# A change to a kernel

A Trainium2 kernel in Tile for eight cores. Each change is traced through the code before it is run; then its result is given, and at the end why.

## The inputs

From the reference program:

~~~python
D_MODEL = 1024
BATCH = 1
SEQ = 128
DEPTH = 1
DEC_BATCH = 1
DEC_SEQ = 256
PAST_LEN = 128
GRID_W = 64
N_HEADS = 8
HEAD_DIM = 64
V_DIM = 2 * HEAD_DIM
AXIS_DIM = HEAD_DIM // 2
ROPE_THETA = 10000.0
N_FOURIER_GROUPS = 4
FOURIER_GROUP = D_MODEL // N_FOURIER_GROUPS
D_FF = 2816
N_EXPERTS = 8
TOP_K = 2
Q_BLOCK = 128
EPS = 1e-6
SUBLN_EPS = 1e-5
N_MOD = 6
LAMBDA_INIT_0 = 0.8 - 0.6 * math.exp(-0.3 * 0)
kernel_name = "hybrid_diffattn_fnet_prefix_diffusion_step"
F32 = jnp.float32
_drawn_inputs = setup_float32
def setup_float32(seed: int = 0) -> dict:
    key = jax.random.key(0)
    ks = iter(jax.random.split(key, 40))
    nrm = lambda shape, s: jax.random.normal(next(ks), shape, F32) * s
    gain = lambda n: 1.0 + 0.02 * jax.random.normal(next(ks), (n,), F32)
    d = D_MODEL
    inv_d = d ** -0.5
    return {
        "x_prompt": nrm((BATCH, SEQ, d), 1.0),
        "x_sample": nrm((DEC_BATCH, DEC_SEQ, d), 1.0),
        "c": nrm((DEC_BATCH, d), 1.0),
        "cache_k_0": nrm((DEC_BATCH, PAST_LEN, N_HEADS, 2 * HEAD_DIM), 1.0),
        "cache_v_0": nrm((DEC_BATCH, PAST_LEN, N_HEADS, V_DIM), 1.0),
        "c_ctx": nrm((d,), 1.0),
        "ada_w_0": nrm((d, N_MOD * d), 0.5 * inv_d),
        "ada_b_0": nrm((N_MOD * d,), 0.02),
        "norm1_g_0": gain(d),
        "norm2_g_0": gain(d),
        "w_qkv_0": nrm((d, 3 * N_HEADS * 2 * HEAD_DIM), inv_d),
        "lambda_q1_0": nrm((HEAD_DIM,), 0.1),
        "lambda_k1_0": nrm((HEAD_DIM,), 0.1),
        "lambda_q2_0": nrm((HEAD_DIM,), 0.1),
        "lambda_k2_0": nrm((HEAD_DIM,), 0.1),
        "subln_g_0": gain(V_DIM),
        "w_o_0": nrm((N_HEADS * V_DIM, d), inv_d),
        "w_gu_0": nrm((d, 2 * D_FF), inv_d),
        "w_down_0": nrm((D_FF, d), D_FF ** -0.5),
        "ada_w_1": nrm((d, N_MOD * d), 0.5 * inv_d),
        "ada_b_1": nrm((N_MOD * d,), 0.02),
        "norm1_g_1": gain(d),
        "norm2_g_1": gain(d),
        "w_fourier_1": nrm((d, d), inv_d),
        "w_router_1": nrm((d, N_EXPERTS), inv_d),
        "w_gu_e_1": nrm((N_EXPERTS, d, 2 * D_FF), inv_d),
        "w_down_e_1": nrm((N_EXPERTS, D_FF, d), D_FF ** -0.5),
        "final_norm_g": gain(d),
    }
def setup_float32(seed=0):
    import zlib
    import numpy as np
    out = dict(_drawn_inputs(seed))
    spreads = {}
    factors = {'norm1_g_0': 3.117,
     'norm2_g_0': 5.082,
     'lambda_k1_0': 3.571,
     'lambda_q2_0': 3.299,
     'lambda_k2_0': 4.447,
     'subln_g_0': 8.0,
     'norm1_g_1': 52.994,
     'norm2_g_1': 8.987,
     'final_norm_g': 9.599,
     'cache_k_0': 8.0,
     'cache_v_0': 8.0}
    for name, (base, spread) in spreads.items():
        noise = np.random.default_rng([zlib.crc32(name.encode()), seed]).standard_normal(out[name].shape)
        drawn = base * np.exp(spread * noise) if base else spread * noise
        out[name] = __import__('jax').numpy.asarray(drawn.astype(out[name].dtype))
    for name, factor in factors.items():
        out[name] = (out[name] * factor).astype(out[name].dtype)
    return out
def setup_inputs():
    return {k: jnp.asarray(v).astype(jnp.bfloat16) for k, v in setup_float32(0).items()}
~~~

## The kernel

This version passes the check below. Parts that the changes do not touch are left out, as marked.

~~~python
import math
import numpy as np
import concourse.bass as bass
from concourse import mybir
BF = mybir.dt.bfloat16
F32 = mybir.dt.float32
F16 = mybir.dt.float16
U32 = mybir.dt.uint32
I32 = mybir.dt.int32
AF = mybir.ActivationFunctionType
ALU = mybir.AluOpType
AX = mybir.AxisListType
GROUPS = [list(range(8))]
NOSYNC = mybir.DependencyInfo(mybir.DependencyClass.NoSync, mybir.DependencyReason.DATA)
SYNC = mybir.DependencyInfo(mybir.DependencyClass.Sync, mybir.DependencyReason.DATA)
STREAMS = ((0, 0, 128), (1, 128, 384))
FF = ((0, 128), (128, 256), (256, 352))
def input_shard_spec():
    C = ("core_a", "core_b", "hbm")
    return {
        "c": (None, C),
        "c_ctx": (C,),
# ... lines 23 to 30 left out
def _tables():
    rows = 4
    row = np.repeat(np.arange(rows), 64).astype(np.float64)
    col = np.tile(np.arange(64), rows).astype(np.float64)
# ... lines 35 to 38 left out
    rope = np.stack([np.tile(cos, 4), np.tile(sin, 4)], 1).reshape(2, 128, 512)
# ... lines 40 to 45 left out
    c128, s128 = np.cos(ang), np.sin(ang)
    sp = lambda a: a.reshape(2, 128, 256).transpose(1, 0, 2).reshape(128, 512)
    ident = np.eye(128)
    upper = np.triu(np.ones((128, 128)), 1)
    tstr = np.zeros((128, 6))
    tstr[:, 0] = 1
    tstr[:, 3] = 1
    tstr[:, 5] = 1
    iota = np.tile(np.arange(1.0, 129.0), (128, 1))
    h16 = np.concatenate([ident, np.ones((128, 128)), sp(c256), sp(s256), -sp(s256), c128, -s128, upper, iota, tstr], 1).astype(np.float16)
    sel = np.zeros((128, 2, 128))
    sel[0:2, 0] = 1
    sel[2:4, 1] = 1
    h16 = np.concatenate([h16, sel.reshape(128, 256).astype(np.float16)], 1)
    f32 = np.concatenate([rope, ident, np.ones((128, 128)), np.tile(np.arange(8.0), (128, 3))], 1)
    swap = np.zeros((128, 128))
    swap[np.arange(128), np.arange(128) ^ 16] = 1
    f32 = np.concatenate([f32, np.tile(cos.T, (2, 1)), np.tile(sin.T, (2, 1)), swap], 1).astype(np.float32)
    return h16, f32
def kernel(tc, ins, outs):
    nc = tc.nc
    V, S, G, T = nc.vector, nc.scalar, nc.gpsimd, nc.tensor
    h16_np, f32_np = _tables()
    h16_d = nc.inline_tensor(h16_np, name="tab16")
    f32_d = nc.inline_tensor(f32_np, name="tab32")
    pid = nc.partition_id()
    with tc.sbuf_pool(name="sb", bufs=1) as pool, tc.psum_pool(name="pp", bufs=8) as pp:
        PAR = {mybir.EngineType.PE, mybir.EngineType.Activation, mybir.EngineType.DVE}
        TAGS = {"ada": "W1", "wedA": "W1", "xTb": "W2", "wedB": "W2", "wqkv": "W3", "kvr": "W3", "wedC": "W3",
                "xt": "X1", "oR": "X1", "dr": "X1", "xkr": "X1", "yb": "X1",
                "hh": "X2", "n2r": "X2", "n3r": "X2", "hd": "X2",
                "hl": "X3", "e1r": "X3", "dn": "X3", "cw": "X3", "fr": "X2",
                "wgu": "G4", "weg4": "G4", "wd": "G5", "weg5": "G5", "sq": "weg0", "lamv": "weg1", "lp": "weg2",
                "sWb": "Y2", "wcs": "Y2", "qT": "Y3", "rb2": "Y3", "ab": "Y3", "selt": "Y6", "yr": "Y6", "wf": "Y6", "tabT": "weg3",
                "wo": "Y7", "hg": "Y7", "kT": "Y4", "hid": "Y4", "yo": "Y4",
                "sel5": "Y2", "e0r": "Y8", "lgr": "Y8"}
        def sb(shape, dt, name):
            tag = TAGS.get(name, name)
            return pool.tile(shape, dt, name=name, tag=tag)
        def scr(name, dt=F32):
            return pool.tile([128, 384 if dt == F32 else 768], dt, name=name, tag="f384", bufs=7)
        def ps(name):
            return pp.tile([128, 512], F32, name=name, tag="ps")
        def ps16(name):
            return pp.tile([128, 1024], F16, name=name, tag="ps")
        def psb(name):
            return pp.tile([128, 1024], BF, name=name, tag="ps")
        def after(d, anchor):
            if anchor is not None:
                tc.add_manual_dep(d.ins, anchor.ins.name, SYNC, reason="pace")
        def behind(inst, anchor):
            tc.add_manual_dep(inst.ins, anchor.ins.name, NOSYNC, reason="order")
            return inst
        def warm(n, gate=None, cols=512):
            p = ps("warm")
            lhs = wz[:, 0:128] if gate is None else gate
            for _ in range(n):
                T.matmul(p[:, 0:cols], lhs, wz[:, 0:cols], start=True, stop=True)
# ... lines 104 to 109 left out
        ones = sb([128, 2], BF, "ones")
        V.memset(ones[:], 1.0)
        cT = sb([128, 2], BF, "cT")
        nc.scalar.dma_start(out=cT[:, 0:1], in_=ins["c_ctx"][:].rearrange("(p o) -> p o", o=1))
        nc.scalar.dma_start(out=cT[:, 1:2], in_=ins["c"][:, :].rearrange("o p -> p o"))
        pre = sb([128, 1], F32, "pre")
        S.activation(pre[:], nhalf[:, 0:1], AF.Exp)
        ada_sb = sb([128, 12288], BF, "ada")
        ada0, ada1 = ada_sb[:, 0:6144], ada_sb[:, 6144:12288]
        nc.sync.dma_start(out=ada0[:, 0:2048], in_=ins["ada_w_0"][:, 0:2048])
        th1 = sb([128, 256], F16, "th1")
        nc.sync.dma_start(out=th1[:], in_=h16_d[:, 0:256])
        xt = sb([128, 3, 1024], BF, "xt")
        nc.sync.dma_start(out=xt[:, 0, :], in_=ins["x_prompt"][0])
# ... lines 124 to 132 left out
        def load_qkv(k, anchor):
            after(nc.sync.dma_start(out=wqkv[:, k], in_=wq4[:, k, :, bass.ds(pid * 128, 128)]), anchor)
# ... lines 135 to 138 left out
        def load_small(anchor):
            def go_(o, i):
                after(nc.gpsimd.dma_start(out=o, in_=i), anchor)
            for i, nm in enumerate(("lambda_q1_0", "lambda_k1_0", "lambda_q2_0", "lambda_k2_0")):
                go_(lamv[:, i, :], ins[nm][:].rearrange("(o f) -> o f", o=1).broadcast_to([128, 64]))
            go_(vb[48:96, :], ins["ada_b_1"][:].rearrange("(a b) -> a b", b=128))
            for i, nm in enumerate(("norm2_g_0", "norm1_g_1", "norm2_g_1", "final_norm_g")):
                go_(vg[8 * i + 8:8 * i + 16, :], ins[nm][:].rearrange("(a b) -> a b", b=128))
            go_(vg[40:41, :], ins["subln_g_0"][:].rearrange("(a b) -> a b", a=1))
            go_(wr[:], ins["w_router_1"][:, :].rearrange("(k p) n -> p k n", p=128))
            go_(wro[:], ins["w_router_1"][bass.ds(pid * 128, 128), :])
# ... lines 150 to 155 left out
        TSTR = th2[:, 2048:2054].rearrange("p (t s) -> p t s", t=3)
# ... lines 157 to 160 left out
        wf = sb([128, 2, 4, 128], BF, "wf")
        wfr = ins["w_fourier_1"][:, :].rearrange("(g j p) n -> p j g n", j=2, p=128)
        def load(o, i, anchor):
            after(nc.sync.dma_start(out=o, in_=i), anchor)
        def load_base(anchor):
            load(wo[:], ins["w_o_0"][:, :].rearrange("(k p) n -> p k n", p=128), anchor)
            for h in range(3):
                load(ada1[:, 2048 * h:2048 * h + 2048], ins["ada_w_1"][:, 2048 * h:2048 * h + 2048], anchor)
            load(th2[:], h16_d[:, 256:2310], anchor)
            for j in range(2):
                load(wf[:, j, :, :], wfr[:, j], anchor)
            for u in range(2):
                for h in range(2):
                    load(wgu[:, 4 * h:4 * h + 4, 352 * u:352 * u + 352], wgr[:, 4 * h:4 * h + 4, bass.ds(pid * 352 + 2816 * u, 352)], anchor)
            load(wd[:, 0:2, :], ins["w_down_0"][0:256, :].rearrange("(k p) n -> p k n", p=128), anchor)
            load(wd[0:96, 2, :], ins["w_down_0"][256:352, :], anchor)
        weg = []
        wedt = []
        def wed(f):
            return wedt[0][:, f] if f < 12 else wedt[1][:, f - 12] if f < 18 else wedt[2][:, f - 18]
# ... lines 181 to 183 left out
        def load_experts(n, anchor):
            for _ in range(n):
                if not pieces:
                    return
                p = pieces.pop()
                if isinstance(p, int):
                    if p in (0, 12, 18):
                        h = (0, 12, 18).index(p)
                        wedt.append(sb([128, (12, 6, 4)[h], 1024], BF, ("wedA", "wedB", "wedC")[h]))
                    base = 0 if p < 12 else 12 if p < 18 else 18
                    load(wedt[-1][:, p - base:p - base + 2], edr[:, p:p + 2], anchor)
                else:
                    g, u, k = p
                    lo, hi = 512 * g, min(512 * g + 512, 2816)
                    if g >= len(weg):
                        weg.append(sb([128, 8, 2, hi - lo], BF, f"weg{g}"))
                    load(weg[g][:, 4 * k:4 * k + 4, u, :], egr[:, 4 * k:4 * k + 4, 2816 * u + lo:2816 * u + hi], anchor)
        def exchange(moves):
            with tc.collective(replica_groups=GROUPS, shared_outs=[m[0] for m in moves], sems=len(moves)) as cc:
                for sem, (dst, src, kind, pat) in zip(cc.sems, moves):
                    inc = cc.remote_dma_broadcast_einops(dst, src, remote_sem=sem, **{kind: pat})
                    cc.wait_inc(sem, inc, acquire=[dst])
        def gather(dst, src):
            return (dst, src, "repeat", "R p f -> S p R f")
        def alltoall(dst, src):
            return (dst, src, "rearrange", "R p S f -> S p R f")
        def rsqrt(out, in_):
            n = in_.shape[1]
            return G.tensor_tensor(out=out, in0=in_, in1=nhalf[:, 0:n], op=ALU.pow)
        ec = sb([128, 2], F32, "ec")
        S.activation(ec[:], cT[:], AF.Exp, scale=-1.0)
        V.tensor_scalar(out=ec[:], in0=ec[:], scalar1=1.0, scalar2=None, op0=ALU.add)
        V.reciprocal(ec[:], ec[:])
        sc32 = sb([128, 2], F32, "sc32")
        V.tensor_tensor(out=sc32[:], in0=ec[:], in1=cT[:], op=ALU.mult)
        s4 = sb([128, 2, 2], F16, "s4")
        V.tensor_copy(s4[:, :, 0], sc32[:])
        V.tensor_tensor(out=s4[:, :, 1], in0=sc32[:], in1=s4[:, :, 0], op=ALU.subtract)
        def ada(wt, cols, pt, base):
            for n, c0 in enumerate(cols):
                T.matmul(pt[:, base + 4 * n:base + 4 * n + 4], wt[:, c0:c0 + 128], s4[:].rearrange("p c h -> p (c h)"), start=True, stop=True)
        warm(12)
        pa = ps("pa")
        ada(ada0, [128 * i for i in range(16)], pa, 0)
        e0s = sb([128, 32], F32, "e0s")
        anchor_e0 = V.tensor_reduce(out=e0s[:], in_=pa[:, 0:64].rearrange("p (n h) -> p n h", h=2), op=ALU.add, axis=AX.X)
        e0r = sb([128, 8, 32], F32, "e0r")
        exchange([gather(e0r[:], e0s[:])])
        tf = sb([128, 280], F32, "tf")
        tabT = sb([128, 1192], F32, "tabT")
        selt = sb([4, 768], F16, "selt")
        nc.sync.dma_start(out=selt[:, 0:256], in_=h16_d[0:4, 2310:2566])
        I32T, O32 = tf[:, 0:128], tf[:, 128:256]
        IOTA8 = tf[:, 256:280].rearrange("p (t e) -> p t e", t=3)
        SEL = selt[:, 0:256].rearrange("p (c n) -> p c n", c=2)
        for k in range(1, 8):
            load_qkv(k, anchor_e0)
        nc.sync.dma_start(out=tf[:], in_=f32_d[:, 1024:1304])
        nc.sync.dma_start(out=tabT[:, 0:640], in_=f32_d[:, 1304:1944])
        COST, SINT, SWAP, RST = tabT[:, 0:256], tabT[:, 256:512], tabT[:, 512:640], tabT[:, 640:1152]
        nc.sync.dma_start(out=ada0[:, 2048:4096], in_=ins["ada_w_0"][:, 2048:4096])
        rope = [pool.tile([128, 512], F32, name=f"rope{t}", tag="sgm", bufs=2) for t in range(2)]
        for t in range(2):
            nc.sync.dma_start(out=rope[t][:], in_=f32_d[:, 512 * t:512 * t + 512])
        kc = sb([128, 128], BF, "kc")
        vc = sb([128, 128], BF, "vc")
# ... lines 250 to 255 left out
        IB = sb([128, 128], BF, "IB")
# ... lines 257 to 260 left out
        r0 = sb([128, 3], F32, "r0")
        def x_square(t):
            S.activation(sq[:], xt[:, t, :], AF.Square, accum_out=ss0[:, t:t + 1])
        px = [None] * 3
# ... lines 265 to 272 left out
        def px_copy(fn, t, lo, hi):
            fn(xTb[:, lo:hi, 128 * t:128 * t + 128], px[t][:, 128 * lo:128 * hi].rearrange("p (j n) -> p j n", n=128))
        x_square(0)
        px_copy(S.copy, 0, 0, 8)
        bT1 = sb([128, 56], F32, "bT1")
        V.tensor_copy(bT1[:], pv[:, 0:56])
        px_copy(V.tensor_copy, 1, 0, 8)
        px_copy(V.tensor_copy, 2, 0, 5)
        px_copy(S.copy, 2, 5, 8)
        warm(4, IB[:])
        m0 = tabT[:, 1160:1192].rearrange("p (a b c) -> p a b c", a=2, b=8)
        V.tensor_reduce(out=tabT[:, 1160:1192], in_=e0r[:].rearrange("p r f -> p f r"), op=ALU.add, axis=AX.X)
        V.tensor_tensor(out=tabT[:, 1160:1192].rearrange("p (n c) -> p n c", c=2), in0=tabT[:, 1160:1192].rearrange("p (n c) -> p n c", c=2),
                        in1=bT1[:, 0:16].unsqueeze(2).broadcast_to([128, 16, 2]), op=ALU.add)
        a1 = sb([128, 8, 2], F32, "a1")
        V.scalar_tensor_tensor(out=a1[:], in0=m0[:, 1], scalar=1.0, in1=bT1[:, 48:56].unsqueeze(2).broadcast_to([128, 8, 2]), op0=ALU.add, op1=ALU.mult)
        hh = sb([128, 8, 384], F16, "hh")
        hl = sb([128, 8, 384], F16, "hl")
        pq = [ps(f"pq{t}") for t in range(3)]
        wqf = wqkv[:].rearrange("p k t n -> p k (t n)")
        sh4 = sb([128, 8, 2, 2], F16, "sh4")
        def qkv(j, t):
            T.matmul(pq[t][:, 0:384], hh[:, j, 128 * t:128 * t + 128], wqf[:, j, :], start=(j == 0), stop=False, skip_group_check=True)
            return T.matmul(pq[t][:, 0:256], hl[:, j, 128 * t:128 * t + 128], wqf[:, j, 0:256], start=False, stop=(j == 7), skip_group_check=True)
        def shifts():
            for j in range(8):
                T.matmul(psw0[0:4, 0:256], sh4[:, j].rearrange("p c h -> p (c h)"), wqf[:, j, 128:384], start=(j == 0), stop=(j == 7), skip_group_check=True)
            for i in range(2):
                for j in range(8):
                    T.matmul(psc[:, 4 * i:4 * i + 4], wqf[:, j, 128 * i:128 * i + 128], sh4[:, j].rearrange("p c h -> p (c h)"), start=(j == 0), stop=(j == 7), skip_group_check=True)
        sw0 = selt[:, 256:768].rearrange("p (h n) -> p h n", h=2)
        sWb = sb([128, 2, 256], F32, "sWb")
        sWc = tabT[:, 1152:1156].rearrange("p (i c) -> p i c", i=2)
        sWr = tabT[:, 1156:1160].rearrange("p (i c) -> p i c", i=2)
        bT = sb([128, 96], F32, "bT")
        gT = sb([128, 41], F32, "gT")
        anchor_qkv = None
        for j in range(8):
# ... lines 311 to 315 left out
            for st, lo, hi in STREAMS:
                V.scalar_tensor_tensor(out=hl[:, j, lo:hi], in0=xTb[:, j, lo:hi], scalar=a1[:, j, st:st + 1], in1=hh[:, j, lo:hi], op0=ALU.mult, op1=ALU.subtract)
            if j == 0:
                V.tensor_copy(sh4[:, :, :, 0], m0[:, 0])
                V.tensor_tensor(out=sh4[:, :, :, 1], in0=m0[:, 0], in1=sh4[:, :, :, 0], op=ALU.subtract)
            if j == 6:
                psw0, psc = ps("psw0"), ps("psc")
                shifts()
            for t in range(3):
                last = qkv(j, t)
            anchor_qkv = anchor_qkv or last
            if j == 6:
                x_square(1)
                V.tensor_reduce(out=tabT[:, 1152:1156], in_=psc[:, 0:8].rearrange("p (n h) -> p n h", h=2), op=ALU.add, axis=AX.X)
                S.copy(sw0[:, 0, :], psw0[0:4, 0:256])
                V.tensor_tensor(out=sw0[:, 1, :], in0=psw0[0:4, 0:256], in1=sw0[:, 0, :], op=ALU.subtract)
                psr0 = ps("psr0")
                T.matmul(psr0[:, 0:4], SWAP, tabT[:, 1152:1156], start=True, stop=True)
        load_base(anchor_qkv)
        x_square(2)
        V.tensor_scalar(out=r0[:], in0=ss0[:], scalar1=1.0 / 1024, scalar2=1e-6, op0=ALU.mult, op1=ALU.add)
        rsqrt(r0[:], r0[:])
        V.tensor_copy(tabT[:, 1156:1160], psr0[:, 0:4])
        for i in range(2):
            V.tensor_scalar(out=RST[:, 256 * i:256 * i + 256], in0=COST, scalar1=sWc[:, i, 1:2], scalar2=None, op0=ALU.mult)
            V.scalar_tensor_tensor(out=RST[:, 256 * i:256 * i + 256], in0=SINT, scalar=sWr[:, i, 1:2], in1=RST[:, 256 * i:256 * i + 256], op0=ALU.mult, op1=ALU.add)
        swb = ps("swb")
        for c in range(2):
            for h in range(2):
                T.matmul(swb[:, 256 * c:256 * c + 256], SEL[:, c, :], sw0[:, h, :], start=(h == 0), stop=(h == 1), skip_group_check=True)
        S.copy(sWb[:].rearrange("p c n -> p (c n)"), swb[:])
        pT = ps("pT")
        T.matmul(pT[:], I32T, RST, start=True, stop=False, skip_group_check=True)
        xT = pool.tile([128, 384], F32, name="xT", tag="res", bufs=2)
        G.tensor_copy(xT[:], xTb[:, bass.ds(pid, 1), :].rearrange("p o n -> p (o n)"))
        v16 = sb([128, 3, 128], F16, "v16")
        kv = sb([128, 256], BF, "kv")
        qT = sb([128, 384], F32, "qT")
        kT = sb([128, 512], F32, "kT")
        mx = sb([128, 3, 2], F32, "mx")
        su = sb([128, 3, 2], F32, "su")
        c0 = sb([128, 3, 2], F32, "c0")
        ra = sb([128, 3], F32, "ra")
        orr = sb([128, 3], F32, "orr")
# ... lines 360 to 366 left out
        oT = pool.tile([128, 384], F16, name="oT", tag="s16", bufs=2)
        KR = ((0, 128), (128, 512), (128, 512))
        W = (128, 384, 384)
        u1, u2 = [None] * 3, [None] * 3
        def rope_rot(t):
            u1[t], u2[t] = scr("u1"), scr("u2")
            V.scalar_tensor_tensor(out=u1[t][:, 0:256], in0=pq[t][:, 0:256], scalar=r0[:, t:t + 1], in1=rope[t - 1][:, 0:256], op0=ALU.mult, op1=ALU.mult)
            pv4 = pq[t][:, 0:256].rearrange("p (b h f) -> p b h f", h=2, f=16)
            t24 = u2[t][:, 0:256].rearrange("p (b h f) -> p b h f", h=2, f=16)
            rp4 = rope[t - 1][:, 256:512].rearrange("p (b h f) -> p b h f", h=2, f=16)
            for h in range(2):
                V.scalar_tensor_tensor(out=t24[:, :, h, :], in0=pv4[:, :, 1 - h, :], scalar=r0[:, t:t + 1], in1=rp4[:, :, h, :], op0=ALU.mult, op1=ALU.mult)
        def tr(t):
            for u in (u1[t], u2[t]):
                for i in range(2):
                    T.matmul(pT[:, 256 * i + 128 * t - 128:256 * i + 128 * t], u[:, 128 * i:128 * i + 128], I32T, start=False, stop=(u is u2[t]), skip_group_check=True)
        sps = {}
        def scores(t):
            for m in range(2):
                sps[t, m] = ps("s")[:, 0:W[t]]
            for m in range(2):
                a = T.matmul(sps[t, m], qT[64 * m:64 * m + 64, 128 * t:128 * t + 128], kT[64 * m:64 * m + 64, KR[t][0]:KR[t][1]], start=True, stop=True)
            return a
        def row_max(t):
            for m in range(2):
                V.tensor_reduce(out=mx[:, t, m:m + 1], in_=sps[t, m], op=ALU.max, axis=AX.X)
            V.tensor_scalar(out=mx[:, t, :], in0=mx[:, t, :], scalar1=-0.125, scalar2=None, op0=ALU.mult)
        ee, at, aT, po = {}, {}, {}, {}
        def exps(t):
            for m in range(2):
                ee[t, m] = scr("ee")
                S.activation(ee[t, m][:, 0:W[t]], sps[t, m], AF.Exp, bias=mx[:, t, m:m + 1], scale=0.125, accum_out=su[:, t, m:m + 1])
        def mix(t):
            V.reciprocal(c0[:, t, :], su[:, t, :])
            V.scalar_tensor_tensor(out=ra[:, t:t + 1], in0=su[:, t, 0:1], scalar=c0[:, t, 1:2], in1=nlam[:], op0=ALU.mult, op1=ALU.mult)
            at[t] = pool.tile([128, 384], F16, name="at", tag="at", bufs=2)
            V.scalar_tensor_tensor(out=at[t][:, 0:W[t]], in0=ee[t, 1][:, 0:W[t]], scalar=ra[:, t:t + 1], in1=ee[t, 0][:, 0:W[t]], op0=ALU.mult, op1=ALU.add)
        def at_transpose(t):
            pat = ps16("pat")
            for b in range(W[t] // 128):
                T.transpose(pat[:, 128 * b:128 * b + 128], at[t][:, 128 * b:128 * b + 128], I16)
            aT[t] = pool.tile([128, 384], F16, name="aT", tag="aT", bufs=2)
            S.copy(aT[t][:, 0:W[t]], pat[:, 0:W[t]])
        def av(t):
            po[t] = ps("po")
            vs = [v16[:, 0, :]] if t == 0 else [v16[:, 1, :], v16[:, 2, :], vc[:]]
            for b in range(len(vs)):
                T.matmul(po[t][:, 0:128], aT[t][:, 128 * b:128 * b + 128], vs[b], start=(b == 0), stop=(b == len(vs) - 1))
        def square(t):
            osq = scr("osq")
            S.activation(osq[:, 0:128], po[t][:, 0:128], AF.Square, scale=c0[:, t, 0:1], accum_out=orr[:, t:t + 1])
        qk0 = scr("qk0")
        S.mul(qk0[:, 0:256], pq[0][:, 0:256], r0[:, 0:1])
        rope_rot(1)
        p0 = ps("p0")
        for i in range(2):
            T.transpose(p0[:, 128 * i:128 * i + 128], qk0[:, 128 * i:128 * i + 128], I32T)
        S.activation(qT[:, 0:128], p0[:, 0:128], AF.Identity, bias=sWc[:, 0, 0:1])
        S.activation(kT[:, 0:128], p0[:, 128:256], AF.Identity, bias=sWc[:, 1, 0:1])
        rope_rot(2)
        pkc = psb("pkc")
        T.transpose(pkc[:, 0:128], kc[:], IB[:])
        tr(1)
        S.copy(kT[:, 384:512], pkc[:, 0:128])
        scores(0)
        pv2 = psb("pv2")
        T.transpose(pv2[:, 0:96], vb[:], IB[0:96, 0:96])
        T.transpose(pv2[:, 128:169], vg[:], IB[0:41, 0:41])
        pb2 = ps("pb2")
        ada(ada0, [128 * i for i in range(16, 24)], pb2, 0)
        tr(2)
        V.tensor_copy(qT[:, 128:384], pT[:, 0:256])
        S.copy(kT[:, 128:384], pT[:, 256:512])
        ada(ada0, [128 * i for i in range(24, 48)], pb2, 32)
        scores(1)
        anchor_sc = scores(2)
        load_experts(2, anchor_sc)
        ada(ada1, [128 * i for i in range(48)], pb2, 128)
        V.tensor_tensor(out=lp[:], in0=lamv[:, 0:4:2, :], in1=lamv[:, 1:4:2, :], op=ALU.mult)
        V.tensor_reduce(out=ls[:], in_=lp[:], op=ALU.add, axis=AX.X)
        S.activation(le[:], ls[:], AF.Exp)
        row_max(0)
        V.tensor_tensor(out=nlam[:], in0=le[:, 1:2], in1=le[:, 0:1], op=ALU.subtract)
        V.tensor_scalar(out=nlam[:], in0=nlam[:], scalar1=-0.2, scalar2=None, op0=ALU.add)
        exps(0)
        row_max(1)
        exps(1)
        row_max(2)
        exps(2)
        kv32 = scr("kv32")
        V.scalar_tensor_tensor(out=kv32[:, 0:256], in0=pq[0][:, 128:384], scalar=r0[:, 0:1], in1=sWb[:, 0, :], op0=ALU.mult, op1=ALU.add)
        for t in (1, 2):
            V.scalar_tensor_tensor(out=v16[:, t, :], in0=pq[t][:, 256:384], scalar=r0[:, t:t + 1], in1=sWb[:, 1, 128:256], op0=ALU.mult, op1=ALU.add)
        mix(1)
        at_transpose(1)
        av(1)
        square(1)
        mix(2)
        at_transpose(2)
        mix(0)
        V.tensor_copy(bT[:], pv2[:, 0:96])
        V.tensor_copy(gT[:], pv2[:, 128:169])
        S.copy(v16[:, 0, :], kv32[:, 128:256])
        V.tensor_reduce(out=e1s[:], in_=pb2[:, 0:320].rearrange("p (n h) -> p n h", h=2), op=ALU.add, axis=AX.X)
        exchange([gather(e1r[:], e1s[:])])
        av(2)
        square(2)
        at_transpose(0)
        av(0)
        square(0)
        S.copy(kv[:], kv32[:, 0:256])
        V.tensor_scalar(out=orr[:], in0=orr[:], scalar1=1.0 / 128, scalar2=1e-5, op0=ALU.mult, op1=ALU.add)
        rsqrt(orr[:], orr[:])
        V.scalar_tensor_tensor(out=of[:], in0=orr[:], scalar=0.8, in1=c0[:, :, 0], op0=ALU.mult, op1=ALU.mult)
        warm(6, aT[2][:, 0:128])
        poT = ps16("poT")
        on = sb([128, 3, 128], F16, "on")
# ... lines 484 to 490 left out
        V.tensor_scalar(out=oT[:], in0=poT[:, 0:384], scalar1=gT[:, 40:41], scalar2=None, op0=ALU.mult)
# ... lines 492 to 495 left out
        wcs = sb([128, 4, 2, 2, 128], F16, "wcs")
# ... lines 497 to 502 left out
        psw = [ps("psw0"), ps("psw1")]
        def ffn_shift(u):
            for k in range(8):
                T.matmul(psw[u][0:2, 0:352], sh16[:, 0, k, :], wgu[:, k, 352 * u:352 * u + 352], start=(k == 0), stop=(k == 7))
        def mods(name, r0_, n, b0):
            md = sb([128, n, 8, 2], F32, name)
            f = md[:].rearrange("p a b c -> p (a b c)")
            V.tensor_reduce(out=f, in_=e1r[:, :, r0_:r0_ + 16 * n].rearrange("p r f -> p f r"), op=ALU.add, axis=AX.X)
            f = md[:].rearrange("p a b c -> p (a b) c")
            V.tensor_tensor(out=f, in0=f, in1=bT[:, b0:b0 + 8 * n].unsqueeze(2).broadcast_to([128, 8 * n, 2]), op=ALU.add)
            mo = sb([128, n, 2], F32, name + "o")
            V.tensor_copy(mo[:], md[:, :, bass.ds(pid, 1), :].rearrange("p a o c -> p a (o c)"))
            return md, mo
# ... lines 516 to 520 left out
        def scale_own(i, mo, n):
            V.tensor_scalar(out=ao[:, i, :], in0=mo[:, n, :], scalar1=1.0, scalar2=go[:, i:i + 1], op0=ALU.add, op1=ALU.mult)
# ... lines 523 to 525 left out
        def residual(name, psum, x, g):
            y = pool.tile([128, 384], F32, name=name, tag="res", bufs=2)
            for st, lo, hi in STREAMS:
                V.scalar_tensor_tensor(out=y[:, lo:hi], in0=psum[:, lo:hi], scalar=g[:, st:st + 1], in1=x[:, lo:hi], op0=ALU.mult, op1=ALU.add)
            return y
# ... lines 531 to 536 left out
        def send_norm(name, x, a, filler):
            xs = pool.tile([128, 384], F16, name=name + "s", tag="s16", bufs=2)
# ... lines 539 to 541 left out
            x_sq = pool.tile([128, 768], BF, name=name + "q", tag="f384", bufs=7)[:, 0:384]
# ... lines 543 to 559 left out
        def fill_ffn(gate):
            nonlocal md1, mo1
            warm(7, gate)
            md1, mo1 = mods("md1", 64, 6, 48)
            scale_own(1, mo1, 1)
            scale_own(2, mo1, 4)
            V.tensor_copy(sh16[:, 1], md1[:, 0])
            V.tensor_copy(sh16[:, 2], md1[:, 3])
            for u in range(2):
                swt.append(scr("swt"))
                S.copy(swt[u][0:2, 0:352], psw[u][0:2, 0:352])
        def ffn_shift_columns():
            pst = ps("pst")
            for u in range(2):
                for f, (f0, f1) in enumerate(FF):
                    T.transpose(pst[0:f1 - f0, 4 * f + 2 * u:4 * f + 2 * u + 2], swt[u][0:2, f0:f1], I32T[0:2, 0:2])
            for f, (f0, f1) in enumerate(FF):
                S.copy(sw[0:f1 - f0, 2 * f:2 * f + 2, :].rearrange("p a b -> p (a b)"), pst[0:f1 - f0, 4 * f:4 * f + 4])
# ... lines 578 to 580 left out
        rb2 = None
        anchor_ffn = None
        for f, (f0, f1) in enumerate(FF):
            w = f1 - f0
            pg = []
            for u in range(2):
                p = ps("pgu")
                for k in range(8):
                    m = T.matmul(p[0:w, 0:384], wgu[:, k, 352 * u + f0:352 * u + f1], xr2[:, k, :], start=(k == 0), stop=(k == 7))
                    anchor_ffn = anchor_ffn or m
                pg.append(p)
                if f == 0 and u == 0:
                    ffn_shift_columns()
                    pb = ps("rb2p")
                    for t in range(3):
                        T.matmul(pb[:, 128 * t:128 * t + 128], r2[:, t:t + 1].broadcast_to([128, 128]), I32T, start=True, stop=True, skip_group_check=True)
                    rb2 = sb([128, 384], F32, "rb2")
                    S.copy(rb2[:], pb[:, 0:384])
            tg, tu, sg = scr("tg"), scr("tu"), scr("sg")
            V.tensor_tensor(out=tg[0:w, :], in0=pg[0][0:w, 0:384], in1=rb2[0:w, :], op=ALU.mult)
            V.tensor_tensor(out=tu[0:w, :], in0=pg[1][0:w, 0:384], in1=rb2[0:w, :], op=ALU.mult)
            for st, lo, hi in STREAMS:
# ... lines 603 to 611 left out
        def down(c, f):
            w = FF[f][1] - FF[f][0]
            T.matmul(pd[c][:, 0:384], wd[0:w, f, 128 * c:128 * c + 128], hid[0:w, f, :], start=(f == 0), stop=(f == 2))
        def evac(c):
            down(c, 2)
            if c % 2:
                S.copy(dn[:, c, :], pd[c][:, 0:384])
            else:
                V.tensor_copy(dn[:, c, :], pd[c][:, 0:384])
# ... lines 621 to 641 left out
        V.tensor_tensor(out=ga[:], in0=rows[:, 0:2], in1=rows[:, 2:4], op=ALU.mult)
# ... lines 643 to 646 left out
        V.tensor_tensor(out=shg[:], in0=psh[:, 0:2], in1=G1_1, op=ALU.mult)
# ... lines 648 to 670 left out
        x3tm = pool.tile([128, 512], F32, name="x3tm", tag="sgm", bufs=2)
        x3ta = pool.tile([128, 512], F32, name="x3ta", tag="sgm", bufs=2)
# ... lines 673 to 677 left out
        def rowmul(out, a, i, parts=(0, 1)):
            if 0 in parts:
                V.tensor_tensor(out=out[:, 0:128], in0=a[:, 0:128], in1=i[:, 0], op=ALU.mult)
            if 1 in parts:
                V.tensor_tensor(out=out[:, 128:384].rearrange("p (t f) -> p t f", t=2), in0=a[:, 128:384].rearrange("p (t f) -> p t f", t=2),
                                in1=i[:, 1].unsqueeze(1).broadcast_to([128, 2, 128]), op=ALU.mult)
        def fill_fourier(gate):
            S.copy(x3f[:], x3[:])
            for st, lo, L in ((0, 0, 128), (1, 128, 256)):
                V.scalar_tensor_tensor(out=x3f[:, lo:lo + 1], in0=shg[:, st:st + 1], scalar=math.sqrt(L / 256.0), in1=x3[:, lo:lo + 1], op0=ALU.mult, op1=ALU.add)
            warm(3, gate)
            ptm = ps("ptm")
            for t in range(3):
                T.transpose(ptm[:, 128 * t:128 * t + 128], x3f[:, 128 * t:128 * t + 128], I32T)
            S.copy(x3tm[:, 0:384], ptm[:, 0:384])
            warm(3)
        xr3, r3, _ = send_norm("n3", x3, ao[:, 1], fill_fourier)
        r3s = sb([128, 3], F32, "r3s")
        V.tensor_scalar(out=r3s[:, 0:1], in0=r3[:, 0:1], scalar1=1.0 / math.sqrt(128 * 256), scalar2=None, op0=ALU.mult)
        V.tensor_scalar(out=r3s[:, 1:3], in0=r3[:, 1:3], scalar1=1.0 / 256, scalar2=None, op0=ALU.mult)
        ab = sb([128, 3, 256], F16, "ab")
        anchor_mix = None
        def feat(t):
            nonlocal anchor_mix
            p = ps("pab")
            for k in range(8):
                m = T.matmul(p[:, 0:256], xr3[:, k, 128 * t:128 * t + 128], wcs[:, k // 2, k % 2].rearrange("p c n -> p (c n)"), start=(k == 0), stop=(k == 7))
                anchor_mix = anchor_mix or m
            if t == 1:
                V.tensor_scalar(out=ab[:, t, :], in0=p[:, 0:256], scalar1=r3s[:, t:t + 1], scalar2=None, op0=ALU.mult)
            else:
                S.mul(ab[:, t, :], p[:, 0:256], r3s[:, t:t + 1])
        pmx, pmy, pmt, plg = ps("pmx"), ps("pmy"), ps("pmt"), ps("plg")
        x4 = pool.tile([128, 384], F32, name="x4", tag="res", bufs=2)
        x4q = pool.tile([128, 768], BF, name="x4q", tag="f384", bufs=7)
        xkt = scr("xkt")
        def logits(t):
            T.matmul(plg[:, 9 * t:9 * t + 8], x4[:, 128 * t:128 * t + 128], wra[:, min(t, 1), :], start=True, stop=True, skip_group_check=True)
            T.matmul(plg[:, 9 * t + 8:9 * t + 9], x4q[:, 128 * t:128 * t + 128], ones[:, 0:1], start=True, stop=True, skip_group_check=True)
# ... lines 717 to 725 left out
        V.scalar_tensor_tensor(out=x4[:, 0:128], in0=pmx[:, 0:128], scalar=G1_1[:, 0:1], in1=x3f[:, 0:128], op0=ALU.mult, op1=ALU.add)
        S.activation(x4q[:, 0:128], x4[:, 0:128], AF.Square)
        KT = ((1, 0), (1, 1), (2, 0), (2, 1))
# ... lines 729 to 734 left out
        V.scalar_tensor_tensor(out=x4[:, 128:384], in0=pmy[:, 0:256], scalar=G1_1[:, 1:2], in1=x3f[:, 128:384], op0=ALU.mult, op1=ALU.add)
# ... lines 736 to 741 left out
        xk = pool.tile([128, 384], F16, name="xk", tag="s16", bufs=2)
        V.tensor_tensor(out=xk[:], in0=xkt[:], in1=x3ta[:, 0:384], op=ALU.add)
# ... lines 744 to 753 left out
        x4t = pool.tile([128, 384], F32, name="x4t", tag="res", bufs=2)
# ... lines 755 to 762 left out
        V.tensor_reduce(out=lg0[:].rearrange("p t e -> p (t e)"), in_=lgr[:].rearrange("p r f -> p f r"), op=ALU.add, axis=AX.X)
        r4 = sb([128, 3], F32, "r4")
        V.tensor_scalar(out=r4[:], in0=lg0[:, :, 8], scalar1=1.0 / 1024, scalar2=1e-6, op0=ALU.mult, op1=ALU.add)
# ... lines 766 to 769 left out
        V.tensor_tensor(out=lg[:], in0=lg0[:, :, 0:8], in1=r4[:].unsqueeze(2).broadcast_to([128, 3, 8]), op=ALU.mult)
        V.tensor_tensor(out=lg[:], in0=lg[:], in1=swr[:], op=ALU.add)
# ... lines 772 to 774 left out
        V.tensor_tensor(out=mk[:], in0=lg[:], in1=top[:, :, 1:2].broadcast_to([128, 3, 8]), op=ALU.is_ge)
# ... lines 776 to 782 left out
        V.scalar_tensor_tensor(out=poso[:], in0=own(ppos[:, 0:24]), scalar=1.0, in1=own(mkf), op0=ALU.add, op1=ALU.mult)
# ... lines 784 to 814 left out
        def expert(b):
# ... lines 816 to 821 left out
            selr = pool.tile([128, 3, 128], F16, name="selr", tag="aT", bufs=2)
            sel1 = pool.tile([128, 3, 128], F16, name="sel1", tag="aT", bufs=2)
# ... lines 824 to 854 left out
            def combine_select(e):
                sels.append(sel5[:, e] if e < 5 else pool.tile([128, 3, 128], F16, name="selg", tag="at" if e < 7 else "s16", bufs=2))
                for t in range(3):
                    V.tensor_scalar(out=sels[e][:, t, :], in0=IOTA, scalar1=pa_[:, t, e:e + 1], scalar2=gates[:, t, e:e + 1], op0=ALU.is_equal, op1=ALU.mult)
            for g in range(6):
# ... lines 860 to 871 left out
                sgm = pool.tile([128, 512], F32, name="sgm", tag="sgm", bufs=2)
# ... lines 873 to 886 left out
            yr = sb([128, 8, 128], F16, "yr")
# ... lines 888 to 902 left out
        x5, x5q = pool.tile([128, 384], F32, name="x5", tag="res", bufs=2), scr("x5q")
        fso = sb([128, 3], F32, "fso")
        fo = pool.tile([128, 384], F16, name="fo", tag="s16", bufs=2)
        c = slice(0, 256)
        V.tensor_tensor(out=x5[:, c].rearrange("p (t f) -> p t f", t=2), in0=pc[:, c].rearrange("p (t f) -> p t f", t=2), in1=rows[:, 4:6], op=ALU.mult)
        V.tensor_tensor(out=x5[:, c], in0=x5[:, c], in1=x4t[:, c], op=ALU.add)
        c = slice(256, 384)
        V.tensor_tensor(out=x5[:, c], in0=pc[:, c], in1=rows[:, 5], op=ALU.mult)
        V.tensor_tensor(out=x5[:, c], in0=x5[:, c], in1=x4t[:, c], op=ALU.add)
# ... lines 912 to 925 left out
        V.tensor_tensor(out=fo[:].rearrange("p (t f) -> p t f", t=3), in0=x5[:].rearrange("p (t f) -> p t f", t=3), in1=rows[:, 6:7].broadcast_to([128, 3, 128]), op=ALU.mult)
# ... lines 927 to 930 left out
        V.tensor_reduce(out=r5[:], in_=fsr[:].rearrange("p r t -> p t r"), op=ALU.add, axis=AX.X)
        V.tensor_scalar(out=r5[:], in0=r5[:], scalar1=1.0 / 1024, scalar2=1e-6, op0=ALU.mult, op1=ALU.add)
# ... lines 933 to 942 left out
~~~

## The check

Each version is built for the chip and then run in the instruction-level simulator with its race detector on. The run must end, and the outputs must be finite and agree with the reference within bounds. A version can fail by a data race, a semaphore race, a deadlock, NaN or inf, wrong values, a read of memory that it has not written, or a refusal by the build. The simulator fills memory that was never written with NaN and refuses most reads of bytes that still belong to an earlier tile. Tile gives a tile its slot at its first write; tiles of one tag take their slots in the order in which the code first writes them, while other ready work may be reordered; a deadlock over slots is found when the kernel is built.

## Change 1, to the kernel above

~~~diff
--- before.py
+++ after.py
@@ -53,10 +53,6 @@
     tstr[:, 5] = 1
     iota = np.tile(np.arange(1.0, 129.0), (128, 1))
     h16 = np.concatenate([ident, np.ones((128, 128)), sp(c256), sp(s256), -sp(s256), c128, -s128, upper, iota, tstr], 1).astype(np.float16)
-    sel = np.zeros((128, 2, 128))
-    sel[0:2, 0] = 1
-    sel[2:4, 1] = 1
-    h16 = np.concatenate([h16, sel.reshape(128, 256).astype(np.float16)], 1)
     f32 = np.concatenate([rope, ident, np.ones((128, 128)), np.tile(np.arange(8.0), (128, 3))], 1)
     swap = np.zeros((128, 128))
     swap[np.arange(128), np.arange(128) ^ 16] = 1
@@ -76,7 +72,7 @@
                 "hh": "X2", "n2r": "X2", "n3r": "X2", "hd": "X2",
                 "hl": "X3", "e1r": "X3", "dn": "X3", "cw": "X3", "fr": "X2",
                 "wgu": "G4", "weg4": "G4", "wd": "G5", "weg5": "G5", "sq": "weg0", "lamv": "weg1", "lp": "weg2",
-                "sWb": "Y2", "wcs": "Y2", "qT": "Y3", "rb2": "Y3", "ab": "Y3", "selt": "Y6", "yr": "Y6", "wf": "Y6", "tabT": "weg3",
+                "sWb": "Y2", "wcs": "Y2", "qT": "Y3", "rb2": "Y3", "ab": "Y3", "yr": "Y6", "wf": "Y6", "tabT": "weg3",
                 "wo": "Y7", "hg": "Y7", "kT": "Y4", "hid": "Y4", "yo": "Y4",
                 "sel5": "Y2", "e0r": "Y8", "lgr": "Y8"}
         def sb(shape, dt, name):
@@ -110,7 +106,7 @@
         ones = sb([128, 2], BF, "ones")
         V.memset(ones[:], 1.0)
         cT = sb([128, 2], BF, "cT")
-        nc.scalar.dma_start(out=cT[:, 0:1], in_=ins["c_ctx"][:].rearrange("(p o) -> p o", o=1))
+        nc.sync.dma_start(out=cT[:, 0:1], in_=ins["c_ctx"][:].rearrange("(p o) -> p o", o=1))
         nc.scalar.dma_start(out=cT[:, 1:2], in_=ins["c"][:, :].rearrange("o p -> p o"))
         pre = sb([128, 1], F32, "pre")
         S.activation(pre[:], nhalf[:, 0:1], AF.Exp)
@@ -222,7 +218,7 @@
         def ada(wt, cols, pt, base):
             for n, c0 in enumerate(cols):
                 T.matmul(pt[:, base + 4 * n:base + 4 * n + 4], wt[:, c0:c0 + 128], s4[:].rearrange("p c h -> p (c h)"), start=True, stop=True)
-        warm(12)
+        warm(8)
         pa = ps("pa")
         ada(ada0, [128 * i for i in range(16)], pa, 0)
         e0s = sb([128, 32], F32, "e0s")
@@ -230,12 +226,9 @@
         e0r = sb([128, 8, 32], F32, "e0r")
         exchange([gather(e0r[:], e0s[:])])
         tf = sb([128, 280], F32, "tf")
-        tabT = sb([128, 1192], F32, "tabT")
-        selt = sb([4, 768], F16, "selt")
-        nc.sync.dma_start(out=selt[:, 0:256], in_=h16_d[0:4, 2310:2566])
+        tabT = sb([128, 1194], F32, "tabT")
         I32T, O32 = tf[:, 0:128], tf[:, 128:256]
         IOTA8 = tf[:, 256:280].rearrange("p (t e) -> p t e", t=3)
-        SEL = selt[:, 0:256].rearrange("p (c n) -> p c n", c=2)
         for k in range(1, 8):
             load_qkv(k, anchor_e0)
         nc.sync.dma_start(out=tf[:], in_=f32_d[:, 1024:1304])
@@ -279,10 +272,10 @@
         px_copy(V.tensor_copy, 1, 0, 8)
         px_copy(V.tensor_copy, 2, 0, 5)
         px_copy(S.copy, 2, 5, 8)
-        warm(4, IB[:])
-        m0 = tabT[:, 1160:1192].rearrange("p (a b c) -> p a b c", a=2, b=8)
-        V.tensor_reduce(out=tabT[:, 1160:1192], in_=e0r[:].rearrange("p r f -> p f r"), op=ALU.add, axis=AX.X)
-        V.tensor_tensor(out=tabT[:, 1160:1192].rearrange("p (n c) -> p n c", c=2), in0=tabT[:, 1160:1192].rearrange("p (n c) -> p n c", c=2),
+        warm(5)
+        m0 = tabT[:, 1162:1194].rearrange("p (a b c) -> p a b c", a=2, b=8)
+        V.tensor_reduce(out=tabT[:, 1162:1194], in_=e0r[:].rearrange("p r f -> p f r"), op=ALU.add, axis=AX.X)
+        V.tensor_tensor(out=tabT[:, 1162:1194].rearrange("p (n c) -> p n c", c=2), in0=tabT[:, 1162:1194].rearrange("p (n c) -> p n c", c=2),
                         in1=bT1[:, 0:16].unsqueeze(2).broadcast_to([128, 16, 2]), op=ALU.add)
         a1 = sb([128, 8, 2], F32, "a1")
         V.scalar_tensor_tensor(out=a1[:], in0=m0[:, 1], scalar=1.0, in1=bT1[:, 48:56].unsqueeze(2).broadcast_to([128, 8, 2]), op0=ALU.add, op1=ALU.mult)
@@ -295,15 +288,12 @@
             T.matmul(pq[t][:, 0:384], hh[:, j, 128 * t:128 * t + 128], wqf[:, j, :], start=(j == 0), stop=False, skip_group_check=True)
             return T.matmul(pq[t][:, 0:256], hl[:, j, 128 * t:128 * t + 128], wqf[:, j, 0:256], start=False, stop=(j == 7), skip_group_check=True)
         def shifts():
-            for j in range(8):
-                T.matmul(psw0[0:4, 0:256], sh4[:, j].rearrange("p c h -> p (c h)"), wqf[:, j, 128:384], start=(j == 0), stop=(j == 7), skip_group_check=True)
-            for i in range(2):
+            for i in range(3):
                 for j in range(8):
                     T.matmul(psc[:, 4 * i:4 * i + 4], wqf[:, j, 128 * i:128 * i + 128], sh4[:, j].rearrange("p c h -> p (c h)"), start=(j == 0), stop=(j == 7), skip_group_check=True)
-        sw0 = selt[:, 256:768].rearrange("p (h n) -> p h n", h=2)
-        sWb = sb([128, 2, 256], F32, "sWb")
-        sWc = tabT[:, 1152:1156].rearrange("p (i c) -> p i c", i=2)
-        sWr = tabT[:, 1156:1160].rearrange("p (i c) -> p i c", i=2)
+        sWb = sb([128, 3, 128], F32, "sWb")
+        sWc = tabT[:, 1152:1158].rearrange("p (i c) -> p i c", i=3)
+        sWr = tabT[:, 1158:1162].rearrange("p (i c) -> p i c", i=2)
         bT = sb([128, 96], F32, "bT")
         gT = sb([128, 41], F32, "gT")
         anchor_qkv = None
@@ -318,32 +308,31 @@
             if j == 0:
                 V.tensor_copy(sh4[:, :, :, 0], m0[:, 0])
                 V.tensor_tensor(out=sh4[:, :, :, 1], in0=m0[:, 0], in1=sh4[:, :, :, 0], op=ALU.subtract)
+            if j == 4:
+                x_square(1)
+            if j == 5:
+                x_square(2)
             if j == 6:
-                psw0, psc = ps("psw0"), ps("psc")
+                psc = ps("psc")
                 shifts()
             for t in range(3):
                 last = qkv(j, t)
             anchor_qkv = anchor_qkv or last
             if j == 6:
-                x_square(1)
-                V.tensor_reduce(out=tabT[:, 1152:1156], in_=psc[:, 0:8].rearrange("p (n h) -> p n h", h=2), op=ALU.add, axis=AX.X)
-                S.copy(sw0[:, 0, :], psw0[0:4, 0:256])
-                V.tensor_tensor(out=sw0[:, 1, :], in0=psw0[0:4, 0:256], in1=sw0[:, 0, :], op=ALU.subtract)
+                V.tensor_reduce(out=tabT[:, 1152:1158], in_=psc[:, 0:12].rearrange("p (n h) -> p n h", h=2), op=ALU.add, axis=AX.X)
                 psr0 = ps("psr0")
                 T.matmul(psr0[:, 0:4], SWAP, tabT[:, 1152:1156], start=True, stop=True)
         load_base(anchor_qkv)
-        x_square(2)
         V.tensor_scalar(out=r0[:], in0=ss0[:], scalar1=1.0 / 1024, scalar2=1e-6, op0=ALU.mult, op1=ALU.add)
         rsqrt(r0[:], r0[:])
-        V.tensor_copy(tabT[:, 1156:1160], psr0[:, 0:4])
+        V.tensor_copy(tabT[:, 1158:1162], psr0[:, 0:4])
         for i in range(2):
             V.tensor_scalar(out=RST[:, 256 * i:256 * i + 256], in0=COST, scalar1=sWc[:, i, 1:2], scalar2=None, op0=ALU.mult)
             V.scalar_tensor_tensor(out=RST[:, 256 * i:256 * i + 256], in0=SINT, scalar=sWr[:, i, 1:2], in1=RST[:, 256 * i:256 * i + 256], op0=ALU.mult, op1=ALU.add)
         swb = ps("swb")
-        for c in range(2):
-            for h in range(2):
-                T.matmul(swb[:, 256 * c:256 * c + 256], SEL[:, c, :], sw0[:, h, :], start=(h == 0), stop=(h == 1), skip_group_check=True)
-        S.copy(sWb[:].rearrange("p c n -> p (c n)"), swb[:])
+        for n, (i, c) in enumerate(((1, 0), (2, 0), (2, 1))):
+            T.matmul(swb[:, 128 * n:128 * n + 128], sWc[:, i, c:c + 1].broadcast_to([128, 128]), I32T, start=True, stop=True, skip_group_check=True)
+        S.copy(sWb[:].rearrange("p c n -> p (c n)"), swb[:, 0:384])
         pT = ps("pT")
         T.matmul(pT[:], I32T, RST, start=True, stop=False, skip_group_check=True)
         xT = pool.tile([128, 384], F32, name="xT", tag="res", bufs=2)
@@ -396,17 +385,18 @@
             for m in range(2):
                 ee[t, m] = scr("ee")
                 S.activation(ee[t, m][:, 0:W[t]], sps[t, m], AF.Exp, bias=mx[:, t, m:m + 1], scale=0.125, accum_out=su[:, t, m:m + 1])
-        def mix(t):
+        def mix_scale(t):
             V.reciprocal(c0[:, t, :], su[:, t, :])
             V.scalar_tensor_tensor(out=ra[:, t:t + 1], in0=su[:, t, 0:1], scalar=c0[:, t, 1:2], in1=nlam[:], op0=ALU.mult, op1=ALU.mult)
+        def mix_rows(t, eng):
             at[t] = pool.tile([128, 384], F16, name="at", tag="at", bufs=2)
-            V.scalar_tensor_tensor(out=at[t][:, 0:W[t]], in0=ee[t, 1][:, 0:W[t]], scalar=ra[:, t:t + 1], in1=ee[t, 0][:, 0:W[t]], op0=ALU.mult, op1=ALU.add)
-        def at_transpose(t):
+            eng.scalar_tensor_tensor(out=at[t][:, 0:W[t]], in0=ee[t, 1][:, 0:W[t]], scalar=ra[:, t:t + 1], in1=ee[t, 0][:, 0:W[t]], op0=ALU.mult, op1=ALU.add)
+        def at_transpose(t, copy):
             pat = ps16("pat")
             for b in range(W[t] // 128):
                 T.transpose(pat[:, 128 * b:128 * b + 128], at[t][:, 128 * b:128 * b + 128], I16)
             aT[t] = pool.tile([128, 384], F16, name="aT", tag="aT", bufs=2)
-            S.copy(aT[t][:, 0:W[t]], pat[:, 0:W[t]])
+            copy(aT[t][:, 0:W[t]], pat[:, 0:W[t]])
         def av(t):
             po[t] = ps("po")
             vs = [v16[:, 0, :]] if t == 0 else [v16[:, 1, :], v16[:, 2, :], vc[:]]
@@ -415,7 +405,7 @@
         def square(t):
             osq = scr("osq")
             S.activation(osq[:, 0:128], po[t][:, 0:128], AF.Square, scale=c0[:, t, 0:1], accum_out=orr[:, t:t + 1])
-        qk0 = scr("qk0")
+        qk0, kv32 = scr("qk0"), scr("kv32")
         S.mul(qk0[:, 0:256], pq[0][:, 0:256], r0[:, 0:1])
         rope_rot(1)
         p0 = ps("p0")
@@ -426,21 +416,27 @@
         rope_rot(2)
         pkc = psb("pkc")
         T.transpose(pkc[:, 0:128], kc[:], IB[:])
+        warm(3)
         tr(1)
         S.copy(kT[:, 384:512], pkc[:, 0:128])
+        tr(2)
         scores(0)
+        V.scalar_tensor_tensor(out=kv32[:, 0:256], in0=pq[0][:, 128:384], scalar=r0[:, 0:1], in1=sWb[:, 0:2].rearrange("p c n -> p (c n)"), op0=ALU.mult, op1=ALU.add)
+        for t in (1, 2):
+            V.scalar_tensor_tensor(out=v16[:, t, :], in0=pq[t][:, 256:384], scalar=r0[:, t:t + 1], in1=sWb[:, 2, :], op0=ALU.mult, op1=ALU.add)
+        V.tensor_copy(qT[:, 128:384], pT[:, 0:256])
+        S.copy(kT[:, 128:384], pT[:, 256:512])
+        S.copy(v16[:, 0, :], kv32[:, 128:256])
+        S.copy(kv[:], kv32[:, 0:256])
         pv2 = psb("pv2")
         T.transpose(pv2[:, 0:96], vb[:], IB[0:96, 0:96])
         T.transpose(pv2[:, 128:169], vg[:], IB[0:41, 0:41])
         pb2 = ps("pb2")
-        ada(ada0, [128 * i for i in range(16, 24)], pb2, 0)
-        tr(2)
-        V.tensor_copy(qT[:, 128:384], pT[:, 0:256])
-        S.copy(kT[:, 128:384], pT[:, 256:512])
-        ada(ada0, [128 * i for i in range(24, 48)], pb2, 32)
+        ada(ada0, [128 * i for i in range(16, 32)], pb2, 0)
         scores(1)
         anchor_sc = scores(2)
         load_experts(2, anchor_sc)
+        ada(ada0, [128 * i for i in range(32, 48)], pb2, 64)
         ada(ada1, [128 * i for i in range(48)], pb2, 128)
         V.tensor_tensor(out=lp[:], in0=lamv[:, 0:4:2, :], in1=lamv[:, 1:4:2, :], op=ALU.mult)
         V.tensor_reduce(out=ls[:], in_=lp[:], op=ALU.add, axis=AX.X)
@@ -450,33 +446,30 @@
         V.tensor_scalar(out=nlam[:], in0=nlam[:], scalar1=-0.2, scalar2=None, op0=ALU.add)
         exps(0)
         row_max(1)
+        mix_scale(0)
+        mix_rows(0, G)
         exps(1)
         row_max(2)
+        at_transpose(0, S.copy)
         exps(2)
-        kv32 = scr("kv32")
-        V.scalar_tensor_tensor(out=kv32[:, 0:256], in0=pq[0][:, 128:384], scalar=r0[:, 0:1], in1=sWb[:, 0, :], op0=ALU.mult, op1=ALU.add)
-        for t in (1, 2):
-            V.scalar_tensor_tensor(out=v16[:, t, :], in0=pq[t][:, 256:384], scalar=r0[:, t:t + 1], in1=sWb[:, 1, 128:256], op0=ALU.mult, op1=ALU.add)
-        mix(1)
-        at_transpose(1)
+        mix_scale(1)
+        mix_rows(1, V)
+        av(0)
+        at_transpose(1, S.copy)
+        square(0)
         av(1)
+        mix_scale(2)
+        mix_rows(2, V)
+        at_transpose(2, V.tensor_copy)
         square(1)
-        mix(2)
-        at_transpose(2)
-        mix(0)
-        V.tensor_copy(bT[:], pv2[:, 0:96])
+        av(2)
+        square(2)
         V.tensor_copy(gT[:], pv2[:, 128:169])
-        S.copy(v16[:, 0, :], kv32[:, 128:256])
+        V.tensor_scalar(out=orr[:], in0=orr[:], scalar1=1.0 / 128, scalar2=1e-5, op0=ALU.mult, op1=ALU.add)
+        rsqrt(orr[:], orr[:])
         V.tensor_reduce(out=e1s[:], in_=pb2[:, 0:320].rearrange("p (n h) -> p n h", h=2), op=ALU.add, axis=AX.X)
         exchange([gather(e1r[:], e1s[:])])
-        av(2)
-        square(2)
-        at_transpose(0)
-        av(0)
-        square(0)
-        S.copy(kv[:], kv32[:, 0:256])
-        V.tensor_scalar(out=orr[:], in0=orr[:], scalar1=1.0 / 128, scalar2=1e-5, op0=ALU.mult, op1=ALU.add)
-        rsqrt(orr[:], orr[:])
+        V.tensor_copy(bT[:], pv2[:, 0:96])
         V.scalar_tensor_tensor(out=of[:], in0=orr[:], scalar=0.8, in1=c0[:, :, 0], op0=ALU.mult, op1=ALU.mult)
         warm(6, aT[2][:, 0:128])
         poT = ps16("poT")
@@ -589,7 +582,7 @@
                     m = T.matmul(p[0:w, 0:384], wgu[:, k, 352 * u + f0:352 * u + f1], xr2[:, k, :], start=(k == 0), stop=(k == 7))
                     anchor_ffn = anchor_ffn or m
                 pg.append(p)
-                if f == 0 and u == 0:
+                if f == 0 and u == 1:
                     ffn_shift_columns()
                     pb = ps("rb2p")
                     for t in range(3):
~~~

### Trace

1. The diff in order.
 - `sel` leaves `h16`; `selt` leaves TAGS (tag Y6).
 - The `c_ctx` load moves to `nc.sync`; `warm(12)` becomes `warm(8)`.
 - `selt`, its DMA and `SEL` go; `tabT` grows from 1192 to 1194 columns.
 - `warm(4, IB[:])` becomes `warm(5)`; `m0` moves to columns 1162:1194.
 - `shifts()` makes three column groups in `psc`; `psw0` and `sw0` go; `sWb` becomes `[128, 3, 128]`; `sWc` is 1152:1158, `sWr` 1158:1162.
 - `x_square(1)` and `x_square(2)` move to j = 4 and 5; `swb` is built by three broadcast matmuls.
 - `mix` splits in two, with an engine argument; `at_transpose` takes a copy function.
 - `kv32`, `v16`, `kv` are computed earlier; `tr(2)` and the `ada` pieces are reordered, and a `warm(3)` is added; attention now runs t = 0, 1, 2.
 - `bT` is copied after the e1 exchange; the FFN column work moves to u == 1.

2. Table widths. Without `sel`, `h16` has 128 + 128 + 3·512 + 128 + 128 + 128 + 128 + 6 = 2310 columns. `load(th2[:], h16_d[:, 256:2310], anchor)` ends exactly there, and the only printed reader past 2310 was the removed `selt` DMA. No printed read of `SEL`, `sw0` or `selt` remains. Y6 then starts with `wf`, which loses only a wait on `selt`'s readers.

3. `tabT` layout. The DMA fills 0:640, RST is 640:1152, sWc 1152:1158 (3·2), sWr 1158:1162 (2·2), m0 1162:1194 (2·8·2 = 32). Nothing overlaps and nothing passes 1194. The tile takes 4776 bytes in tag weg3, whose `weg3` is 8·2·512·2 = 16384 bytes, so the slot does not grow. `sWb` shrinks from 2048 to 1536 bytes.

4. Do the shift columns mean the same? For i = 0, 1, 2 the loop writes `psc[:, 4i:4i+4]` as (c, h), eight j each. A `start` at i = 1 clears written-bits of the whole bank, but group 0 is finished by then; the Trainium skill's PSUM page says bits are cleared, not data, so columns 0:4 survive. The groups are consecutive, never open together. The reduce over `psc[:, 0:12]` gives six values ordered (i, c), matching `sWc`. `psr0` takes 1152:1156, i = 0 and 1 only, and its copy lands in 1158:1162, matching `sWr`'s (i, c).

5. `swb`. With lhsT[k, m] = sWc[k, i, c] and rhs the identity, out[m, n] = sWc[n, i, c]: the row broadcast over partitions. Both operands are F32, the same operand form as `r2[:, t:t + 1].broadcast_to([128, 128]), I32T`. The list (1,0), (2,0), (2,1) gives k stream 0, v stream 0, v stream 1. `kv32` reads `sWb[:, 0:2]` as 256 columns, k then v of stream 0; `v16` for t = 1, 2 reads `sWb[:, 2, :]`, v of stream 1. The old code used `sWb[:, 0, :]` and `sWb[:, 1, 128:256]`, the same values. `swb[:, 0:384]` is fully written by three 128-column matmuls, each with `start=True` on disjoint columns.

6. Tag f384, seven slots. First writes run: qk0, u1(1), u2(1), u1(2), u2(2), kv32, ee00, and then ee01 as the eighth. The early `scr("kv32")` call takes no slot until its `V.scalar_tensor_tensor`. ee01 needs qk0, whose readers are the `p0` transposes, earlier and independent of exps. ee10 to ee21 need the four u tiles, freed by `tr(1)` and `tr(2)`, both now ahead of `scores(0)`. osq(0) needs kv32, read by two `S.copy` placed before `exps`. osq(1) and osq(2) need ee00 and ee01, freed by `mix_rows(0, G)`. No wait points forward.

7. PSUM, eight slots. At `pT` the live tiles are pq0 to pq2, psc, psr0, swb, pT; p0 is the eighth. pkc takes psc's slot, freed by the reduce; `warm` and the two s tiles of t = 0 use psr0, swb and p0. That leaves pq0-2, pT, pkc, warm, s00, s01 at most live. pv2 and pb2 wait on pkc's copy, warm's end, or the `kv32`, `v16`, `qT`, `kT` reads, all before them. Then s00, s01, pv2, pb2, s10, s11, s20, s21 make exactly eight. The ninth, `pat` of t = 0, needs s00 or s01: `row_max(0)` and `exps(0)` precede it and need no PSUM tile. Afterwards pat1, po0, po1, pat2, po2 come against slots freed by `exps(0)`, `exps(1)`, `exps(2)` and the pat copies. po0 to po2, pv2, pb2, warm and poT are seven. No cycle.

8. Tags at and aT, two slots each. at2 waits for the t = 0 transposes, whose at0 comes from GpSimd; these do not depend on at2. aT2 is written by `V.tensor_copy` after `av(0)` has read aT0; `av(0)` is ahead of it on TensorE and needs `v16[:, 0, :]`, written earlier by `S.copy`. `warm(6, aT[2][:, 0:128])` reads aT2, which is last in its tag here. Closed.

9. `mix_rows(0, G)`. Inputs `ee[0, 1]`, `ee[0, 0]` and `ra` are SBUF tiles, output `at` is SBUF F16; GpSimd's ban on PSUM is not touched. `ra[:, 0:1]` is written by VectorE in `mix_scale(0)` after `nlam`'s two instructions, and Tile puts the semaphore. Is this instruction accepted on GpSimd? The Trainium skill does not say so by name; it describes elementwise two-input work there as slow but possible. This remains the one residual doubt.

10. Accumulation in `pT`. RST starts the bank, `tr(1)` and `tr(2)` add with start False; the intervening `warm(3)` writes another bank. `qT[:, 128:384]` and `kT[:, 128:384]` are copied after both. `scores(1)` follows those copies. The two copies read one bank on two engines, which Tile serializes within a tensor.

11. `pb2`. Chunks 16 to 31 fill columns 0:64, 32 to 47 fill 64:128, and ada1's 48 fill 128:320. The reduce over 0:320 sees all of them, in the old order.

12. `orr`, `ss0`, `bT`. All three squares precede the `orr` scaling; `r0` follows x_square(2). `sq` in tag weg0 is last used at j = 5, before `load_experts(2, anchor_sc)` writes weg0. `bT` is written before `mods` reads it, and pv2 merely lives longer.

13. FFN at u == 1. `rb2` and `sw` are first read after the u loop, since `tg` and `tu` stand below it. `pst` and `rb2p` come after both pgu tiles; `psw` was evacuated in `fill_ffn`. The bodies of send_norm and lines 603 to 611 are left out, so the count around them is not formed, but pgu1 depends on neither moved tile.

14. `c_ctx` on sync writes column 0 of `cT` while scalar writes column 1: disjoint, and `ec` waits on both.

15. Weighing. No printed place gives a race, a slot cycle, an unwritten read or a value change. The riskiest new access is the GpSimd read of `ee` and `ra` into `at[0]`, closed by the all-SBUF operands in `mix_rows` and Tile's dependency on `mix_scale(0)`. The forecast is a pass, with a build refusal of that instruction as the main alternative.

Verdict before the run: it passes the check (chance of passing: 84 in 100).

### Result

The version was refused by the build.

~~~text
ValueError: I-597: Engine Pool is invalid for TensorScalarPtr instruction. Must be DVE. A scalar_tensor_tensor runs only on the Vector engine (DVE), and the compiler refuses the program. Use nc.vector.scalar_tensor_tensor
~~~

## Trying a fix

Step 9 left this as its residual doubt. The message's Pool is the `G` in `mix_rows(0, G)`; its TensorScalarPtr is `eng.scalar_tensor_tensor` with pointer scalar `ra`, which must run on DVE. Only that call passes GpSimd. Passing `V` suffices; the split, order and tiles of the change stay.

~~~diff
--- before.py
+++ after.py
@@ -448,5 +448,5 @@
         row_max(1)
         mix_scale(0)
-        mix_rows(0, G)
+        mix_rows(0, V)
         exps(1)
         row_max(2)
~~~

All three `mix_rows` calls now run on VectorE, as the old `mix` did. The t = 0 one stands after `row_max(1)` and needs only `exps(0)` and `mix_scale(0)`, neither of which waits on later VectorE work, so at, f384 and PSUM slots still close. No tile or byte is added. The remaining risk is a second fault that the refusal hid, in the reordered PSUM tiles or in left-out lines; a pass is likelier. Chance of passing: 85 in 100.

The patched version passed the check.

The run confirms that moving the t = 0 call to `V` removes the refusal and that no second fault lay behind it for the check; the patched version was not run on a chip. The patch cures the fault for the check. It gives up the placement of that row mix on GpSimd, and with it the chance to run beside VectorE. Writing `V.scalar_tensor_tensor` inside `mix_rows` was another place.

## Why change 1 failed

A `scalar_tensor_tensor` is built for the Vector engine alone; legal operands do not widen that. The rule comes from the build's message. The skill's bar on GpSimd reaching PSUM is not at issue, since `ee`, `ra` and `at` are all SBUF tiles. Before the change the same arithmetic stood in `mix(t)` as `V.scalar_tensor_tensor`, and the written engine name protected it.

On a chip. The build refuses this version, so no program exists and nothing reaches a chip.

The trace in hindsight. Step 9 asked the right question and then left it as "the one residual doubt". Step 15 called the access closed by SBUF operands and a dependency, though neither says which engines accept the opcode; it did name a build refusal of that instruction as the main alternative, but forecast a pass. What was assumed is that elementwise two-input work on GpSimd covers a fused form with a pointer scalar.

The printed code gave a sign, not proof: every other `scalar_tensor_tensor` shown is on `V`, while the printed compute on `G` is `G.tensor_copy` and the `G.tensor_tensor` in `rsqrt`. The chance of 84 was too high for that evidence.

Step 7 has one slip of order: it lists pat1 before po0, while the code runs `av(0)` before `at_transpose(1, S.copy)`. Its closing count of seven stands, since `warm(6, aT[2][:, 0:128])` already waits for the copy out of the last `pat` tile. The patched version keeps this PSUM order and passed.

To carry over. When a change moves an instruction to another engine through an engine argument, check that this exact opcode is accepted there; legal operands and memories do not show it. For `scalar_tensor_tensor` the build accepts only the Vector engine.
